# A change to a kernel

A Trainium2 kernel in raw Bass. Each change is traced through the code before it is run; then its result is given, and at the end why.

## The inputs

From the reference program:

~~~python
D_MODEL = 2048
BATCH = 1
SEQ = 256
DEPTH = 1
CHUNK = 64
N_MEM = 256
NORM_EPS = 1e-6
NEG_INF = -1e30
A_HEADS = 8
A_HEAD_DIM = 128
A_WIDTH = A_HEADS * A_HEAD_DIM
A_LEFT_CHUNKS = 8
A_BAND = (A_LEFT_CHUNKS + 1) * CHUNK
REL_CLIP = 128
B_HEADS = 16
B_HEAD_DIM = 64
B_WIDTH = B_HEADS * B_HEAD_DIM
DECAY_LORA = 64
ICLR_LORA = 64
GN_EPS = 64e-5
C_HEADS = 4
C_HEAD_DIM = 256
C_WIDTH = C_HEADS * C_HEAD_DIM
IN_SPLITS = (A_WIDTH,) * 4 + (B_WIDTH,) * 4 + (DECAY_LORA, ICLR_LORA) + (C_WIDTH,) * 2 + (D_MODEL,) * 3
IN_COLS = sum(IN_SPLITS)
BRANCH_WIDTH = D_MODEL // 2
N_BRANCH = 3
ATTN_HEAD_DIM = 128
ATTN_HEADS = BRANCH_WIDTH // ATTN_HEAD_DIM
ATTN_WIDTH = ATTN_HEADS * ATTN_HEAD_DIM
MOBA_BLOCK = 256
MOBA_TOPK = 3
QUERY_CHUNK = 64
GLA_HEADS = 4
GLA_VAL_DIM = BRANCH_WIDTH // GLA_HEADS
GLA_KEY_DIM = GLA_VAL_DIM // 2
GLA_KEY_WIDTH = GLA_HEADS * GLA_KEY_DIM
GLA_VAL_WIDTH = GLA_HEADS * GLA_VAL_DIM
GLA_GATE_RANK = 16
GLA_GATE_TAU = 16.0
GLA_CHUNK = 64
def setup_inputs(seed=0):
    out = dict(first_inputs(seed))
    for name, value in second_inputs(seed + 1).items():
        if name != "x":
            out[name + "_2"] = value
    return out
def setup_inputs(seed=0):
    import zlib
    import numpy as np
    out = dict(_drawn_inputs(seed))
    spreads = {}
    factors = {'a_q_g': 8.0,
     'a_k_g': 7.344,
     'b_mu_w': 29.662,
     'b_k_k': 62.408,
     'b_ln_b': 6.51,
     'mem_norm_g': 8.0,
     'c_q_g': 8.0,
     'c_k_g': 8.0,
     'gla_b_2': 8.0,
     'gla_norm_w_2': 23.996,
     'norm2_w_2': 4.585,
     'final_norm_w_2': 8.481,
     'a_rel_bias': 3.554,
     'b_k_a': 3.817}
    for name, (base, spread) in spreads.items():
        noise = np.random.default_rng([zlib.crc32(name.encode()), seed]).standard_normal(out[name].shape)
        drawn = base * np.exp(spread * noise) if base else spread * noise
        out[name] = jnp.asarray(drawn.astype(out[name].dtype))
    for name, factor in factors.items():
        out[name] = (out[name] * factor).astype(out[name].dtype)
    return out
~~~

## The kernel

This version passes the check below. Parts that the changes do not touch are left out, as marked.

~~~python
from collections import Counter, namedtuple
from contextlib import ExitStack
import numpy as np
import concourse.bass as bass
from concourse import mybir
ALU = mybir.AluOpType
ACT = mybir.ActivationFunctionType
F32 = mybir.dt.float32
F32R = mybir.dt.float32r
U8 = mybir.dt.uint8
AX = mybir.AxisListType.X
P = 128
T = 256
D = 2048
KD = D // P
BW = 1024
KB = BW // P
CHUNK = 64
NC = T // CHUNK
# ... lines 20 to 23 left out
UNIT = 1024
RING = 4
LEAD = 3
# ... lines 27 to 30 left out
LEVELS = 6
A_COL, B_COL, LORA_COL, C_COL = 0, 4096, 8192, 8320
GA_COL, GB_COL, GC_COL = 10368, 12416, 14464
Q_COL, L_COL, DOWN_COL, V_COL, M_COL = 0, 3072, 6144, 6160, 9232
Block = namedtuple("Block", "weight kt kind col operand evac arg")
# ... lines 36 to 38 left out
def plan_stream():
    blocks, phases = [], {}
    def phase(name, body):
        phases[name] = (len(blocks), len(body))
        blocks.extend(body)
    def values(body, *at):
        return [b._replace(kind="rows") if j in at else b for j, b in enumerate(body)]
    def wide(w, col, n, operand, evac, kt=KD, kind="wide"):
        return [Block(w, kt, kind, col + 512 * j, operand, evac, j) for j in range(n)]
    def rows(w, col, n, operand, evac, kt=KD):
        return wide(w, col, n, operand, evac, kt, "rows")
    def gated(w, gate_col, up, evac):
# ... lines 51 to 58 stand in the diff
                phase(part, [Block("w_in", KD, "pair", B_COL + P * j, "h", "rwkv", j)])
            else:
                phase(part, [Block("w_in", KD, "rows" if j < 6 else "wide", A_COL + 512 * j, "h", "a_cols", j)])
    gate_b = gated("w_in", GB_COL, "w_up_b", "merge0")
    phase("gate_b0", gate_b[:1])
    phase("gate_b", gate_b[1:])
# ... lines 65 to 81 left out
    phase("ffn", [b for i in range(NF) for b in (
        Block("w_ffn_gate_2", KD, "rows", 512 * i, "h", "ffn_gate", i),
        Block("w_ffn_up_2", KD, "rows", 512 * i, "h", "ffn_up", i))])
    phase("ffn_down", rows("w_ffn_down_2", 0, 4, "f", "residual", KF))
    units, first = [], []
    for m, b in enumerate(blocks):
# ... lines 88 to 93 stand in the diff
         ("conv_w_2", 24), ("b_mu_w", 1)]
N_ROW_DMAS = len(ROWS1) + len(ROWS2) + 1
HEAD0 = {"a": 0, "c": 8, "q": 12}
def key_range(which, tt):
# ... lines 98 to 105 stand in the diff
def plan_fill():
    upto, n = {}, 0
    for p in range(-1, KB // 2):
        for step, quarters in FIRST_STEPS if p < 0 else STEPS:
            n += quarters
# ... lines 111 to 117 stand in the diff
    n_units = len(units)
    landed = []
    for n, (m, _) in enumerate(units):
# ... lines 121 to 123 left out
    with ExitStack() as ctx:
        sem_of = {}
        def sem(name):
            if name not in sem_of:
                sem_of[name] = ctx.enter_context(nc.semaphore(name))
            return sem_of[name]
        def sb(name, shape, dt=F32, where=ctx, align=32):
            return where.enter_context(nc.sbuf_tensor(name, shape, dt, align_bytes=align))
        ROW = 4 * P
# ... lines 133 to 135 left out
        xr = sb("xr", [P, 2, D])
        gain = sb("gain", [P, D])
        h_hi = sb("h_hi", [P, KD, T], F32R, align=ROW // 2)
        h_lo = sb("h_lo", [P, KD, T], F32R, align=ROW // 2)
        stat = sb("stat", [P, 16])
        ident = sb("ident", [P, P])
        ones = sb("ones", [P, P])
        blk = sb("blk", [P, P])
        eye = sb("eye", [P, CHUNK])
        centre = sb("centre", [P, CHUNK])
        m_strict = sb("m_strict", [P, CHUNK], U8)
        m_upper = sb("m_upper", [P, 2 * CHUNK], U8)
# ... lines 148 to 153 stand in the diff
        one_minus_mu = sb("one_minus_mu", [P, 3 * KB])
        small = sb("small", [P, 32])
        y_ctx = ExitStack()
        y_hi = sb("y_hi", [P, KB, T], F32R, y_ctx, ROW // 2)
        y_lo = sb("y_lo", [P, KB, T], F32R, y_ctx, ROW // 2)
# ... lines 159 to 162 left out
        arena = sb("arena", [P, ARENA], F32, y_ctx, ROW // 2)
# ... lines 164 to 176 left out
        def area(kb, *shape):
            at, size = int(kb * 256), int(np.prod(shape))
            assert at + size <= ARENA, (kb, shape)
            v = arena[:, at:at + size]
            if len(shape) == 2:
                v = v.rearrange("p (a b) -> p a b", b=shape[1])
            return v
        v1, v2, at = {}, {}, 0
        for name, rows in ROWS1:
            v1[name], at = at, at + rows
        n_rows1, at = at, 0
        for name, rows in ROWS2:
            v2[name], at = at, at + rows
        n_rows2 = at
        def g1(name, t=0):
            return vec1[:, v1[name] + t:v1[name] + t + 1]
        def g2(name, t=0):
            return vec2[:, v2[name] + t:v2[name] + t + 1]
        gp = ctx.enter_context(nc.psum_tensor("gp", [P, 2, UNIT], F32))
        ps = ctx.enter_context(nc.psum_tensor("ps", [P, 4, 512], F32))
# ... lines 197 to 204 stand in the diff
        r_raw = [flat_x[:, 771 * e:771 * (e + 1)].rearrange("p (a b) -> p a b", b=T + 1) for e in range(2)]
        r_d = [flat_x[:, 1542 + 768 * e:1542 + 768 * (e + 1)].rearrange("p (a b) -> p a b", b=T) for e in range(2)]
        r_aa = [flat_x[:, 3078 + T * e:3078 + T * (e + 1)] for e in range(2)]
        lora_x = flat_x[:, 3590:3590 + T]
        w2a2 = gain[:].rearrange("p (a b) -> p a b", a=2)
        hn = gain[:, 0:48]
        r_z = [area(32, 2, T), area(34, 2, T)]
        lora, r_bo = area(36, T + 1), area(36, 2 * T)
# ... lines 213 to 223 left out
        mg, sig, prod = area(32, 2, D), area(48, UNIT), area(52, UNIT)
# ... lines 225 to 258 left out
        def each(v, n, w):
            return v.unsqueeze(1).to_broadcast([P, n, w])
        block = ctx.enter_context(nc.Block())
        class Seen:
            def __init__(self, eng):
                self.eng, self.n = eng, Counter()
            def need(self, name, k=1):
                self.n[name] += k
                self.eng.wait_ge(sem(name), self.n[name])
            def skip(self, name, k=1):
                self.n[name] += k
        def wait_evacuated(eng, m):
            eng.wait_ge(sem(f"evacuated{m % 2}"), m // 2 + 1)
        def units_of(name):
            m0, body = phases[name]
            return range(first[m0], last_unit(m0 + body - 1) + 1)
        def run(unit, name):
            for n in units_of(name):
                unit(n)
        def filler(unit, names):
            todo = [n for name in names for n in units_of(name)]
            def fill(k=1):
                for _ in range(k):
                    if todo:
                        unit(todo.pop(0))
# ... lines 284 to 288 left out
            def fill(p, step):
                while todo and todo[0] - first_todo < upto[p, step] // 4:
                    unit(todo.pop(0))
# ... lines 292 to 299 left out
        def piece(v, j):
            return v[:, :, 512 * j:512 * j + 512]
        def halves(v):
            return v.rearrange("p (a b) -> p a b", a=2)
        def by_tile(v):
            return v.rearrange("p (a b) -> p a b", b=T)
        def tiles4(v, j):
            return v[:, 4 * j:4 * j + 4, :].rearrange("p a b -> p (a b)")
        def source(b, u):
# ... lines 309 to 313 left out
            if b.kind in ("wide", "rows"):
                return w[:, :, b.col:b.col + 512]
            q, base = KINDS[b.kind][1], {"pair": B_COL, "trio": V_COL}[b.kind]
            return w[:, :, base:base + 1024 * q].rearrange("p k (q c) -> p k q c", q=q)[:, :, :, b.col - base:b.col - base + P]
# ... lines 318 to 329 stand in the diff
                if n >= RING:
                    sp.wait_ge(sem("lo_done"), n - RING + 1)
                k, tiles = KINDS[b.kind]
                dst = w_raw[:, slot, 0:k * tiles * P].rearrange("p (k n) -> p k n", k=k)
                if DMAS[b.kind] == 1:
                    sp.dma_start(dst, source(b, u)).then_inc(sem(f"landed{slot}"), 16)
                    return
# ... lines 337 to 343 stand in the diff
                sp.dma_start(rows1[v1[name]:v1[name] + rows, :], src).then_inc(sem("rows_landed"), 16)
            n_dma = len(ROWS1)
            for name, rows in ROWS2:
                at = v2[name]
                if name == "b_mu_w":
                    sp.dma_start(rows2[at:at + 1, 0:64], dram["b_mu_w"]).then_inc(sem("rows_landed"), 16)
                    sp.dma_start(rows2[at:at + 1, 64:128], dram["b_mu_a"]).then_inc(sem("rows_landed"), 16)
                    n_dma += 2
                    continue
                src = dram[name]
                if name == "b_r_k":
                    src = src.rearrange("l h d -> l (h d)")
                src = src.rearrange("l k (r c) -> (l k r) c", c=P) if len(src.shape) == 3 else src.rearrange("l (r c) -> (l r) c", c=P)
# ... lines 357 to 367 stand in the diff
                    sp.wait_ge(sem("y_lo"), KB)
# ... lines 369 to 375 stand in the diff
            for a in range(2):
                for part, cols in (("head", slice(0, 1536)), ("tail", slice(1536, D))):
                    sp.wait_ge(sem(f"out_{part}{a}"), 1)
                    src = xr[:, a, cols] if part == "head" else f_t[:, 1, a * 512:(a + 1) * 512]
                    sp.dma_start(out_rows[a][:, cols], src).then_inc(sem("out_stored"), 16)
            sp.wait_ge(sem("out_stored"), 64)
        @block.gpsimd
        def _(pool):
            seen = Seen(pool)
            def link(ins):
                ins.then_inc(sem("pool_step"), 1)
                seen.need("pool_step")
# ... lines 388 to 396 left out
            pool.memset(blk[64:128, 64:128], 1.0).then_inc(sem("ones_ready"), 1)
            pool.wait_ge(sem("ones_ready"), 1)
            pool.memset(r_cs[:, :, 0:1], 0.0)
            pool.memset(lora[:, 0:1], 0.0).then_inc(sem("zeros_ready"), 1)
# ... lines 401 to 417 left out
            halves = lambda w: w.rearrange("p (b w) -> p b w", w=64)
# ... lines 419 to 423 left out
            link(pool.tensor_tensor(eye[:], ident[:, 0:CHUNK], ident[:, CHUNK:P], ALU.add))
            link(pool.tensor_scalar(centre[:], eye[:], -1.0 / 64, None, ALU.add))
            for l in range(LEVELS):
                w = 1 << l
                pairs = lambda v: v.rearrange("p (b w) -> p b w", w=w)
# ... lines 429 to 435 stand in the diff
            pool.memset(w2a2[0:64, 1, :], 0.0).then_inc(sem("pair_zeros"), 1)
            pool.memset(r_g[:, :, :], 0.0)
# ... lines 438 to 440 left out
            for g in range(KB // 2):
# ... lines 442 to 444 left out
                pool.tensor_copy(r_xt[:, :, :], each(eye[:], NQ, CHUNK)).then_inc(sem("inverse_reset"), 1)
            pool.wait_ge(sem("hn_done"), 4)
            pool.dma_start(ext[:, 0:256], dram["a_rel_bias"].rearrange("l h r -> (l h) r")[:, 1:257]).then_inc(sem("ext_landed"), 16)
# ... lines 448 to 468 left out
            pool.wait_ge(sem("unit_used"), last_unit(phases["mem"][0] + 3) + 1)
            pool.memset(c_bias[:, :, :], 0.0).then_inc(sem("c_bias_ready"), 1)
            pool.wait_ge(sem("cross_lo"), 12)
# ... lines 472 to 486 left out
            pool.dma_start(l_up[0:16, :], dram["gla_w_up_2"].rearrange("l r n -> (l r) n")).then_inc(sem("up_landed"), 16)
# ... lines 488 to 490 left out
        def _(act):
            seen = Seen(act)
            def root(dst, src, eps=EPS):
                at = {EPS: 24, GN_EPS: 25, 0.0: 26}[eps]
                act.activation(dst, src, ACT.Sqrt, bias=small[:, at:at + 1]).then_inc(sem("root_ready"), 1)
            def hi(n):
                slot = n % RING
                if n >= RING:
                    act.wait_ge(sem("unit_used"), n - RING + 1)
                act.wait_ge(sem(f"landed{slot}"), landed[n])
                size = unit_size(n)
                act.activation(in_slot(w_hi, n), w_raw[:, slot, 0:size], ACT.Copy).then_inc(sem("hi_done"), 1)
            def evacuate(m):
                b, g = blocks[m], gp[:, m % 2, :]
                done = sem(f"evacuated{m % 2}")
# ... lines 506 to 508 left out
                act.wait_ge(sem("unit_used"), last_unit(m) + 1)
                tiles = g.rearrange("p (a b) -> p a b", b=T)
                by_head = g.rearrange("p (t h c) -> p t h c", t=2, c=P)
                if kind == "lora":
                    act.activation(lora[:, 1:T + 1], g[:, 0:T], ACT.Copy).then_inc(done, 1)
                elif kind == "rwkv":
# ... lines 515 to 521 left out
                    act.activation(r_raw[e][:, 0:3, 1:T + 1], tiles[:, 0:3, :], ACT.Copy)
                    for q in range(3):
                        act.activation(r_d[e][:, q, :], tiles[:, q, :], ACT.Copy, scale=one_minus_mu[:, 8 * q + a:8 * q + a + 1])
# ... lines 525 to 531 stand in the diff
                        act.activation(a_z[:, 4 * (a - 6):4 * (a - 6) + 4, :], tiles, ACT.Silu).then_inc(done, 1)
                elif kind == "c_cols":
                    if a < 2:
                        act.activation(head_rows(c_q, a), by_head, ACT.Copy).then_inc(done, 1)
                    else:
                        act.activation(c_z[:, 4 * (a - 2):4 * (a - 2) + 4, :], tiles, ACT.Silu).then_inc(done, 1)
                elif kind == "l_cols":
                    if a in (2, 3):
                        act.activation(piece(l_v, a - 2), halves(g), ACT.Copy).then_inc(done, 1)
                    else:
                        dst = {0: l_q[:, :, :], 1: l_k[:, :, :], 4: l_z[:, 0:4, :], 5: l_z[:, 4:8, :]}[a]
                        act.activation(dst, tiles, ACT.Silu if a >= 4 else ACT.Copy).then_inc(done, 1)
                elif kind == "mem":
                    if a >= 2:
                        act.activation(piece(c_v, a - 2), halves(g), ACT.Copy).then_inc(done, 1)
                    else:
                        act.activation(head_rows(c_k, a), by_head, ACT.Copy).then_inc(done, 1)
                elif kind == "gla_down":
                    act.activation(l_down, g[:, 0:T], ACT.Copy).then_inc(done, 1)
                elif kind == "conv":
                    if a >= 2:
                        act.wait_ge(sem("conv_done"), a - 1)
                    act.activation(v_raw[a % 2][:, :, :], tiles[:, 0:3, :], ACT.Copy).then_inc(done, 1)
                elif kind == "gate":
                    wait_evacuated(act, m - 1)
                    act.activation(sig, g, ACT.Sigmoid).then_inc(done, 1)
                elif kind in ("gate_c", "gate_3"):
                    dst = sig_c if kind == "gate_c" else sig_3
                    act.activation(dst[:, a * UNIT:(a + 1) * UNIT], g, ACT.Sigmoid).then_inc(done, 1)
                elif kind == "q_cols":
                    if a >= 4:
                        act.wait_ge(sem("scale1_ready"), 1)
                        for t in range(2):
                            ins = act.activation(q_v[:, t, 512 * (a - 4):512 * (a - 3)], g[:, t * 512:(t + 1) * 512], ACT.Copy,
                                                 scale=stat[:, 8 + t:9 + t])
                        ins.then_inc(done, 1)
                    else:
                        act.activation(q_qk[:, a * UNIT:(a + 1) * UNIT], g, ACT.Copy).then_inc(done, 1)
                elif kind == "ffn_gate":
                    act.wait_ge(sem("scale_ready"), 1)
                    wait_evacuated(act, m - 1)
                    for t in range(2):
                        ins = act.activation(f_t[:, 0, t * 512:(t + 1) * 512], g[:, t * 512:(t + 1) * 512], ACT.Silu,
                                             scale=stat[:, 8 + t:9 + t])
                    ins.then_inc(done, 1)
            def unit(n):
                if n + LEAD < n_units:
                    hi(n + LEAD)
                m, _ = units[n]
                if n == last_unit(m):
                    evacuate(m)
            def cross_high(dst):
                seen.need("cross_turned")
                act.activation(dst, cross[(seen.n["cross_turned"] - 1) % 2], ACT.Copy).then_inc(sem("cross_hi"), 1)
            def row_sums(j, sq, ready):
                act_n["sums"] += 1
                if act_n["sums"] > 1:
                    act.wait_ge(sem("row_sums"), act_n["sums"] - 1)
                for a in range(2):
                    ready(j, a)
                    ins = act.activation(sq[:, a, :], xr[:, a, 512 * j:512 * j + 512], ACT.Square, scale=D ** -0.5,
                                         accum_out=stat[:, 4 * a + j:4 * a + j + 1])
                ins.then_inc(sem("row_sums"), 1)
            def residual_ready(m, a):
                if a == 0:
                    seen.need("row_half")
                else:
                    wait_evacuated(act, m)
            def row_root():
                seen.need("row_mean")
# ... lines 602 to 614 stand in the diff
                    if m == m1 and not next_high:
                        act.activation(small[:, 27:28], small[:, 26:27], ACT.Sqrt)
# ... lines 617 to 627 left out
            def heads_norm(srcs, gains, size, bufs, fill, ready=lambda i: None):
                n0, n, dt = act_n["hn"], 2 * len(srcs), size // P
                halves = [(v, half) for v in srcs for half in range(2)]
                act_n["hn"] += n
                for i, (v, half) in enumerate(halves):
# ... lines 633 to 635 left out
                    act.activation(bufs[i % 2], tiles4(v, half), ACT.Square, scale=size ** -0.5).then_inc(sem("hn_sq"), 1)
# ... lines 637 to 665 left out
            def split_y(g0, dt):
                seen.need("y_t")
                act.activation(y_hi[:, g0 * dt:g0 * dt + dt, :].rearrange("p a b -> p (a b)"), att_t[:, 0:dt * T],
                               ACT.Copy).then_inc(sem("y_hi"), 1)
            def pair_begin(p):
# ... lines 671 to 674 left out
                act.activation(r_aa[e], psA[:, T:2 * T], ACT.Sigmoid, bias=g2("b_a0", p)).then_inc(sem("sigmoids"), 1)
# ... lines 676 to 685 left out
                act.activation(r_e2[:, :, :], r_cm0[:, :, :], ACT.Exp, scale=KAPPA).then_inc(sem("decays"), 1)
# ... lines 687 to 690 left out
            def pairs_end(g):
                act.wait_ge(sem("rwkv_t"), g + 1)
                act.activation(y_hi[:, 2 * g:2 * g + 2, :].rearrange("p a b -> p (a b)"), r_t, ACT.Copy).then_inc(sem("y_hi"), 1)
            def pairs(g):
                fill(g, "prod")
                for l in range(1, LEVELS):
                    act.wait_ge(sem("g_done"), g * (LEVELS - 1) + l)
                    act.activation(one_of_pair(r_g, l, 1), packed(psB, l), ACT.Copy).then_inc(sem("g_read"), 1)
# ... lines 699 to 701 left out
                for c in range(NC):
                    fill(g, f"w{c}")
                act.wait_ge(sem("o_done"), g + 1)
                act.activation(r_dsq, psB, ACT.Square, scale=1.0 / 8)
# ... lines 706 to 718 stand in the diff
            fill.drain()
            fill = planned(unit)
# ... lines 721 to 753 left out
            def mem_high(q):
                act.wait_ge(sem("turn_copied"), 8)
                act.activation(mem_hi[q], mem_t[q], ACT.Copy).then_inc(sem("mem_hi"), 1)
# ... lines 757 to 759 left out
            act.wait_ge(sem("unit_used"), first[phases["mem"][0]])
# ... lines 761 to 782 left out
                    act.wait_ge(sem("unit_used"), first[m0 + 1] + 2 * j + 2)
# ... lines 784 to 824 left out
            act.wait_ge(sem("unit_used"), last_unit(phases["gate_3"][0] - 1) + 1)
# ... lines 826 to 850 left out
        def _(dve):
            seen = Seen(dve)
            def link(ins):
                ins.then_inc(sem("dve_step"), 1)
                seen.need("dve_step")
            def inverse_root(dst, least=None):
                seen.need("root_ready")
                if least is not None:
                    link(dve.tensor_scalar(dst, dst, least, None, ALU.max))
                link(dve.reciprocal(dst, dst))
            def lo(n):
                slot = n % RING
                dve.wait_ge(sem("hi_done"), n + 1)
                size = unit_size(n)
                dve.tensor_tensor(in_slot(w_lo, n), w_raw[:, slot, 0:size], in_slot(w_hi, n).bitcast(F32), ALU.subtract)\
                    .then_inc(sem("lo_done"), 1)
            def evacuate(m):
                b, g = blocks[m], gp[:, m % 2, :]
                done = sem(f"evacuated{m % 2}")
                kind, a = b.evac, b.arg
                if kind in ("merge0", "merge", "merge_c", "merge_3", "residual", "ffn_up"):
                    dve.wait_ge(sem("unit_used"), last_unit(m) + 1)
# ... lines 873 to 875 left out
                elif kind in ("merge", "merge_c", "merge_3"):
# ... lines 877 to 883 left out
                    dve.tensor_tensor(piece(mg, a), piece(mg, a), halves(prod), ALU.add).then_inc(sem("added"), 1)
                elif kind == "residual":
# ... lines 886 to 892 left out
                    ins.then_inc(done, 1)
                elif kind == "ffn_up":
# ... lines 895 to 899 left out
                    ins.then_inc(done, 1)
# ... lines 901 to 910 left out
            def unit(n):
                if n + LEAD < n_units:
                    lo(n + LEAD)
                m, _ = units[n]
                if n == last_unit(m):
                    if blocks[m].evac in ("merge", "merge_c", "merge_3"):
                        dve.wait_ge(sem("lo_done"), n + LEAD + 1)
                    evacuate(m)
            def block_units(m):
                return range(first[m], last_unit(m) + 1)
            def cross_low(dst, rounded):
                seen.need("cross_hi")
                dve.tensor_tensor(dst, cross[(seen.n["cross_hi"] - 1) % 2], rounded.bitcast(F32), ALU.subtract).then_inc(sem("cross_lo"), 1)
            dve_n = Counter()
# ... lines 925 to 954 stand in the diff
                    for n in block_units(m):
                        unit(n)
                        if n == first[m] + TURN_AT and m0 < m <= m1:
                            cross_low(tiles4(h_lo, m - m0 - 1), tiles4(h_hi, m - m0 - 1))
# ... lines 959 to 961 left out
                    if next_rows and m >= m1:
# ... lines 963 to 967 left out
                        dve.tensor_tensor(g_x[j], piece(xr, j), cols, ALU.mult).then_inc(sem("norm_rows"), 1)
            def heads_norm(srcs, size, bufs, fill):
                n0, n, dt = dve_n["hn"], 2 * len(srcs), size // P
                halves = [(v, half) for v in srcs for half in range(2)]
# ... lines 972 to 979 left out
                if dt == 2:
                    dve.wait_ge(sem("hn_parts"), n0 // 2 - 1)
                    parts = means.rearrange("p (h d t) -> p h d t", d=2, t=2)
                    dve.tensor_tensor(hn[:, 0:4 * n].rearrange("p (h t) -> p h t", t=2), parts[:, :, 0, :], parts[:, :, 1, :],
                                      ALU.add).then_inc(sem("hn_sum"), 1)
# ... lines 985 to 987 left out
                def scaled(i):
                    v, half = halves[i]
                    rows = v[:, 4 * half:4 * half + 4, :].rearrange("p (a b) (t c) -> p a b t c", b=dt, t=2)
                    for d in range(dt):
                        part = rows[:, :, d, :, :]
                        scales = hn[:, i * w // n:(i + 1) * w // n].rearrange("p (a t) -> p a t", t=2).unsqueeze(3)
                        ins = dve.tensor_tensor(part, part, scales.to_broadcast([P, 4 // dt, 2, P]), ALU.mult)
                    ins.then_inc(sem("hn_scaled"), 1)
# ... lines 996 to 1002 left out
            def attention(which, n_heads, dt, biases, z, fill, fills):
                h0 = HEAD0[which]
                scale = (dt * P) ** -0.5
# ... lines 1006 to 1055 left out
            def pair_begin(p):
                g, e = p // 2 - 1, p % 2
                raw, d = r_raw[e], r_d[e]
                af, o2 = d[:, 0, :], d[:, 1, :]
# ... lines 1060 to 1112 left out
            def pairs(g):
# ... lines 1114 to 1126 left out
                for l in range(1, LEVELS):
# ... lines 1128 to 1140 left out
                    if l == 4:
                        dve.wait_ge(sem("v_turned"), g + 1)
                        dve.tensor_copy(r_vt[:, :, :], two(psA)).then_inc(sem("v_copied"), 1)
# ... lines 1144 to 1153 left out
                for c in range(NC):
                    dve.wait_ge(sem("w_done"), NC * g + c + 1)
                    dve.tensor_copy(of_pairs(r_w)[:, :, c, :], two(psA[:, 0:2 * CHUNK])).then_inc(sem("w_read"), 1)
# ... lines 1157 to 1160 left out
                    dve.wait_ge(sem("u_done"), NC * g + c + 1)
                    dve.tensor_copy(of_pairs(r_u)[:, :, c, :], two(psC[:, 0:2 * CHUNK])).then_inc(sem("u_read"), 1)
                    if c < NC - 1:
                        dve.wait_ge(sem("s_done"), 3 * g + c + 1)
                        for e in range(2):
                            scale, src = small[:, 16 + 3 * e + c:17 + 3 * e + c], psD[:, e * CHUNK:(e + 1) * CHUNK]
# ... lines 1167 to 1177 left out
                            link(ins)
                    fill(g, f"s{c}")
# ... lines 1180 to 1196 stand in the diff
            fill.drain()
            fill = planned(unit)
# ... lines 1199 to 1228 left out
            dve.tensor_tensor(small[:, 28:30], sums[:, :, 0], sums[:, :, 1], ALU.add).then_inc(sem("mem_mean"), 1)
# ... lines 1230 to 1234 left out
            def mem_low(q):
                seen.need("mem_hi")
                dve.tensor_tensor(tiles4_of(mem_lo, q), mem_t[q], mem_hi[q].bitcast(F32), ALU.subtract).then_inc(sem("mem_lo"), 1)
# ... lines 1238 to 1272 left out
                    dve.wait_ge(sem("cross_lo"), CROSS["norm1_w_2"] + 4)
# ... lines 1274 to 1386 left out
        def _(pe):
            seen = Seen(pe)
# ... lines 1389 to 1392 left out
            def unit(n, part=None):
                m, u = units[n]
                b, slot, s = blocks[m], n % RING, m % 2
                k_tiles, tiles = KINDS[b.kind]
                x_hi, x_lo = operands[b.operand]
                if part in (None, 0):
                    if u == 0 and m >= 2:
                        wait_evacuated(pe, m - 2)
                    pe.wait_ge(sem("lo_done"), n + 1)
                    if m in operand_ready:
                        name, before, size = operand_ready[m]
                        pe.wait_ge(sem(name), before + (u * k_tiles + k_tiles - 1) // size + 1)
                last_k = b.kt - 1
                across = 2 if b.kind == "rows" else tiles
                steps = [(j, c) for j in range(k_tiles) for c in range(across)]
                if part is not None:
                    size = len(steps) // 4
                    steps = steps[part * size:(part + 1) * size]
                for j in sorted({j for j, _ in steps}):
                    k = u * k_tiles + j
                    if b.kind == "rows":
                        wh, wl = (in_slot(w, n)[:, j * 512:(j + 1) * 512] for w in (w_hi, w_lo))
                        for a in [a for i, a in steps if i == j]:
                            o = gp[:, s, a * 512:(a + 1) * 512]
                            xh, xl = (x[k][:, a * P:(a + 1) * P] for x in (x_hi, x_lo))
                            pe.matmul(o, xh, wh, start=(k == 0), stop=False)
                            pe.matmul(o, xl, wh, start=False, stop=False)
                            ins = pe.matmul(o, xh, wl, start=False, stop=(k == last_k))
                        continue
                    for c in [c for i, c in steps if i == j]:
                        o = gp[:, s, c * T:(c + 1) * T]
                        at = (j * tiles + c) * P
                        wh, wl = (in_slot(w, n)[:, at:at + P] for w in (w_hi, w_lo))
                        pe.matmul(o, wh, x_hi[k], start=(k == 0 and c % 2 == 0), stop=False, skip_group_check=True)
                        pe.matmul(o, wh, x_lo[k], start=False, stop=False, skip_group_check=True)
                        ins = pe.matmul(o, wl, x_hi[k], start=False, stop=(k == last_k), skip_group_check=True)
                if part in (None, 3):
                    ins.then_inc(sem("unit_used"), 1)
            def planned_quarters():
# ... lines 1432 to 1434 left out
                def fill(p, step):
                    while todo and total - len(todo) < upto[p, step]:
                        n, part = todo.pop(0)
                        unit(n, part=part)
# ... lines 1439 to 1441 left out
                        unit(n, part=part)
# ... lines 1443 to 1449 stand in the diff
                phases["up_c"][0]: ("y_lo", KB + 8, 2),
                phases["o"][0]: ("cross_lo", CROSS["merged"], 4),
                phases["Q"][0]: ("cross_lo", CROSS["norm1_w_2"], 4),
# ... lines 1453 to 1460 left out
            def turn_rows(e, src):
                if e >= 2:
                    pe.wait_ge(sem("cross_lo"), e - 1)
                for c in range(4):
# ... lines 1465 to 1481 stand in the diff
                    for n in block_units(m):
# ... lines 1483 to 1489 left out
            def turn_next(name, j):
                pe.wait_ge(sem("norm_rows"), 4 * NORMS.index(name) + j + 1)
# ... lines 1492 to 1581 left out
            def pairs(g):
# ... lines 1583 to 1627 left out
                for c in range(NC):
# ... lines 1629 to 1640 left out
                    pe.wait_ge(sem("w_read"), NC * g + c + 1)
                    if c == 0:
                        pe.wait_ge(sem("x_ready"), (g + 1) * (LEVELS - 1))
# ... lines 1644 to 1648 left out
                    pe.wait_ge(sem("u_read"), NC * g + c + 1)
# ... lines 1650 to 1658 left out
                    for e in range(2):
                        q = NC * e + c
                        rt, rk = r_ar[:, q, CHUNK:2 * CHUNK], r_akr[:, q, CHUNK:2 * CHUNK]
                        state = [(r_s[:, 3 * e + c - 1, :], rt)] if c else []
                        ins = on_heads(psB[:, chunk(q)], (r_vt[:, q, :], rk), (r_u[:, q, :], r_arb[:, q, :]), *state)
# ... lines 1664 to 1676 stand in the diff
            pe.wait_ge(sem("pair_zeros"), 1)
            fill = planned_quarters()
# ... lines 1679 to 1724 left out
                    pe.wait_ge(sem("cross_lo"), CROSS["norm1_w_2"] + 4)
# ... lines 1726 to 1795 left out
def kernel(**inputs):
# ... lines 1797 to 1799 left out
    arrays, dram = {}, {}
    for name, a in inputs.items():
        a = np.ascontiguousarray(a)
        arrays[f"in_{name}"] = a
        dram[name] = nc.dram_tensor(f"in_{name}", a.shape, mybir.dt.from_np(a.dtype), kind="ExternalInput").ap()
# ... lines 1805 to 1808 left out
~~~

## The check

Each version is built for the chip and then run in the instruction-level simulator with its race detector on. The run must end, and the outputs must be finite and agree with the reference within bounds. A version can fail by a data race, a semaphore race, a deadlock, NaN or inf, wrong values, a read of memory that it has not written, or a refusal by the build. The simulator fills memory that was never written with NaN and refuses most reads of bytes that still belong to an earlier tile. The race detector takes semaphore waits and drains, with what follows from them, as order. Queue order serves between TensorE's matmuls and transposes, except in the row-tile case below; on another engine it does not order a compute instruction's write after an earlier compute instruction's read, whatever the distance. It also counts as data races, when nothing orders them, two engines on one PSUM bank and 32-partition quadrant, reads included; two matmuls from different row tiles of one tiling mode into one bank and quadrant; and two Pool instructions in which different Q7 cores both read or both write the same 16 partitions, the cores being counted from each operand's start partition. A wait on an engine's compute instruction covers its earlier compute instructions. Most reads of SBUF or PSUM bytes last written under another tensor's name are refused, padding included.

## Change 1, to the kernel above

~~~diff
--- before.py
+++ after.py
@@ -51,8 +51,9 @@
         return [b for j in range(4) for b in (
             Block(w, KD, "rows", gate_col + 512 * j, "h", "gate", j),
             Block(up, KB, "rows", 512 * j, "y", evac, j))]
+    phase("Av", [Block("w_in", KD, "rows", A_COL + 512 * j, "h", "a_cols", j) for j in (4, 5)])
     phase("lora", [Block("w_in", KD, "narrow", LORA_COL, "h", "lora", 0)])
-    for name in ("B0 B1", "B2 B3 A0 A1", "A2 B4 B5 A3", "B6 B7 A4 A5", "A6 A7"):
+    for name in ("B0 B1 B2 B3 A0", "A1 B4 B5", "A2 B6 B7", "A3 A6 A7"):
         for part in name.split():
             j = int(part[1])
             if part[0] == "B":
@@ -88,6 +89,7 @@
         first.append(len(units))
         units.extend((m, u) for u in range(b.kt // KINDS[b.kind][0]))
     return blocks, phases, units, first
+ROWS0 = "norm_g"
 ROWS1 = [("mem_norm_g", 16)]
 ROWS2 = [("b_mu_rkv", 24), ("b_w0", 8), ("b_a0", 8), ("b_k_k", 8), ("b_k_a", 8), ("b_r_k", 8), ("b_ln_w", 8),
          ("b_ln_b", 8), ("a_q_g", 1), ("a_k_g", 1), ("c_q_g", 2), ("c_k_g", 2), ("gla_b_2", 4), ("gla_norm_w_2", 2),
@@ -98,8 +100,8 @@
     return slice(P, T) if which != "c" and tt == 0 else slice(0, T)
 TURN_AT = 1
 MEM_TURN_AT = 40
-STEPS = ([("prod", 5)] + [(f"{s}{l}", q) for l in range(1, LEVELS) for s, q in (("g", 3), ("x", 4))]
-         + [(f"{s}{c}", q) for c in range(NC) for s, q in (("w", 2), ("u", 2), ("s", 3 if c < NC - 1 else 0))]
+STEPS = ([("prod", 4)] + [(f"{s}{l}", q) for l in range(1, LEVELS) for s, q in (("g", 2), ("x", 3))]
+         + [(f"{s}{c}", q) for c in range(NC) for s, q in (("w", 2), ("u", 1), ("s", (3, 3, 2, 0)[c]))]
          + [(f"{s}{e}", q) for e in range(2) for s, q in (("o", 3), ("mean", 4), ("kk", 4), ("var", 7), ("decays", 6))])
 FIRST_STEPS = [("o0", 8), ("mean0", 7), ("kk0", 5), ("var0", 7), ("decays0", 7),
                ("o1", 7), ("mean1", 5), ("kk1", 4), ("var1", 6), ("decays1", 4)]
@@ -111,7 +113,7 @@
             upto[p, step] = n
     return upto
 HN_FILL = {4: (2, 2, 4), 2: (1, 1, 2)}
-NORMS = ("norm_g", "norm1_w_2", "norm2_w_2")
+NORMS = ("norm1_w_2", "norm2_w_2")
 CROSS = {"norm_g": 0, "merged": 4, "norm1_w_2": 8, "merged_2": 12, "norm2_w_2": 16, "ffn": 20}
 def build(nc, dram, out):
     blocks, phases, units, first = plan_stream()
@@ -148,6 +150,7 @@
         m_gla = sb("m_gla", [P, P], U8)
         m_level = [sb(f"m_level{l}", [P, CHUNK // 2], U8) for l in range(LEVELS)]
         m_level_t = [sb(f"m_level_t{l}", [P, CHUNK // 2], U8) for l in range(LEVELS)]
+        vec0 = sb("vec0", [P, KD])
         vec1 = sb("vec1", [P, 16])
         vec2 = sb("vec2", [P, 128])
         one_minus_ka = sb("one_minus_ka", [P, KB])
@@ -197,8 +200,9 @@
         psA, psB, psC, psD = (ps[:, b, :] for b in range(4))
         psAB, psCD = (ps[:, b:b + 2, :].rearrange("p a b -> p (a b)") for b in (0, 2))
         cross = [ps[:, 2 * e:2 * e + 2, :].rearrange("p a b -> p (a b)") for e in range(2)]
-        rows1, rows2, m_work = area(16, P), area(16.5, P), area(81, P)
-        n_x, n_junk = [area(64, 2, 512), area(68, 2, 512)], area(72, 2, 512)
+        rows1, rows2, rows0, m_work = area(16, P), area(16.5, P), area(17, P), area(81, P)
+        x_h, n_junk = [area(56 + 4 * j, UNIT) for j in range(4)], area(72, 2, 512)
+        x_diag, x_cols = area(76, T), area(77, T)
         g_x = [area(56 + 4 * j, 2, 512) for j in range(4)]
         a_q, a_k, a_v, a_z = area(0, KB, T), area(8, KB, T), area(16, 2, BW), area(24, KB, T)
         flat_x = xr[:, :, :].rearrange("p a d -> p (a d)")
@@ -318,12 +322,11 @@
         @block.sync
         def _(sp):
             x_in = dram["x"].rearrange("b (a p) d -> p (b a) d", p=P)
-            for j in range(4):
+            def load_x(j):
                 sp.dma_start(piece(xr, j), piece(x_in, j)).then_inc(sem(f"x_landed{j}"), 16)
             def load_gain(name):
                 src = dram[name]
                 sp.dma_start(gain[:], bass.AP(src.tensor, src.offset, [[0, P], [1, D]])).then_inc(sem("gain_landed"), 16)
-            load_gain("norm_g")
             def unit(n):
                 m, u = units[n]
                 b, slot = blocks[m], n % RING
@@ -337,7 +340,18 @@
                 for j in range(k):
                     sp.dma_start(dst[:, j, :].rearrange("p (q c) -> p q c", q=tiles), source(b, u)[:, j])\
                         .then_inc(sem(f"landed{slot}"), 16)
-            run(unit, "lora")
+            sp.dma_start(rows0[0:KD, :], dram[ROWS0].rearrange("l (r c) -> (l r) c", c=P)).then_inc(sem("g_landed"), 16)
+            v_units = list(units_of("Av"))
+            load_x(0)
+            unit(v_units[0])
+            load_x(1)
+            unit(v_units[1])
+            unit(v_units[2])
+            load_x(2)
+            unit(v_units[3])
+            load_x(3)
+            unit(v_units[4])
+            unit(v_units[5])
             for name, rows in ROWS1:
                 src = dram[name]
                 src = src.rearrange("l (r c) -> (l r) c", c=P) if len(src.shape) == 2 else src.rearrange("(r c) -> r c", c=P)
@@ -357,11 +371,12 @@
                 sp.dma_start(rows2[at:at + rows, :], src).then_inc(sem("rows_landed"), 16)
                 n_dma += 1
             assert n_dma == N_ROW_DMAS
+            for n in v_units[6:]:
+                unit(n)
             for name in phases:
-                if name == "lora":
+                if name == "Av":
                     continue
                 if name == "B1":
-                    sp.wait_ge(sem("norm_rows"), 4)
                     sp.dma_start(w2a2[0:64, 0, :], dram["b_w2"].rearrange("l k n -> (l k) n")).then_inc(sem("w2_landed"), 16)
                     sp.dma_start(w2a2[64:128, 1, :], dram["b_a2"].rearrange("l k n -> (l k) n")).then_inc(sem("w2_landed"), 16)
                 if name == "gate_a":
@@ -369,7 +384,8 @@
                     for j in range(4):
                         sp.dma_start(piece(xr, j), piece(x_in, j)).then_inc(sem("x_again"), 16)
                 if name in ("o", "o2", "ffn_down"):
-                    sp.wait_ge(sem("norm_rows"), 4 * ("o", "o2", "ffn_down").index(name) + 4)
+                    if name != "o":
+                        sp.wait_ge(sem("norm_rows"), 4 * ("o", "o2", "ffn_down").index(name))
                     load_gain({"o": "norm1_w_2", "o2": "norm2_w_2", "ffn_down": "final_norm_w_2"}[name])
                 run(unit, name)
             out_rows = out.rearrange("b (a p) d -> (b a) p d", p=P)
@@ -429,7 +445,7 @@
                 pattern = [[-2 * w, P // (2 * w)], [0, w]]
                 mask(m_level[l][:], (pairs, ALU.is_lt, -w, pattern, 1), (pairs, ALU.is_lt, -2 * w, pattern, 1))
                 mask(m_level_t[l][:], (pairs, ALU.is_lt, 0, pattern, 1), (pairs, ALU.is_lt, -w, pattern, 1))
-            pool.wait_ge(sem("cross_lo"), 4)
+            pool.wait_ge(sem("x_lo"), 4)
             for raw in r_raw:
                 link(pool.memset(raw[:, :, 0:1], 0.0))
             link(pool.memset(w2a2[64:128, 0, :], 0.0))
@@ -525,7 +541,11 @@
                     act.activation(r_z[g % 2][:, e, :], tiles[:, 3, :], ACT.Silu).then_inc(done, 1)
                 elif kind == "a_cols":
                     if a in (4, 5):
-                        act.activation(piece(a_v, a - 4), halves(g), ACT.Copy).then_inc(done, 1)
+                        act.wait_ge(sem("scale0_ready"), 1)
+                        for t in range(2):
+                            ins = act.activation(a_v[:, t, 512 * (a - 4):512 * (a - 3)], g[:, t * 512:(t + 1) * 512], ACT.Copy,
+                                                 scale=stat[:, 8 + t:9 + t])
+                        ins.then_inc(done, 1)
                     elif a < 4:
                         act.activation(head_rows((a_q, a_k)[a // 2], a % 2), by_head, ACT.Copy).then_inc(done, 1)
                     else:
@@ -602,13 +622,18 @@
                 root(stat[:, 8:10], stat[:, 8:10])
             def block_units(m):
                 return range(first[m], last_unit(m) + 1)
-            def norm_high(fill, k):
-                cross_high(tiles4(h_hi, 0))
-                cross_high(tiles4(h_hi, 1))
-                fill(k)
-                cross_high(tiles4(h_hi, 2))
-                fill(k)
-                cross_high(tiles4(h_hi, 3))
+            def x_high(j):
+                seen.need("cross_turned")
+                for c in range(4):
+                    k = 4 * j + c
+                    ins = act.activation(h_hi[:, k, :], cross[j % 2][:, c * T:(c + 1) * T], ACT.Copy, scale=vec0[:, k:k + 1])
+                ins.then_inc(sem("cross_hi"), 1)
+            def x_sums(j):
+                row_sums(j, n_junk, lambda j, a: act.wait_ge(sem(f"x_landed{j}"), 16))
+            def x_high_scaled(j):
+                act.wait_ge(sem("unit_used"), first[phases["Av"][0] + 1] + 2 * j + 2)
+                act.wait_ge(sem("x_scaled"), j + 1)
+                act.activation(tiles4(h_hi, j), x_h[j], ACT.Copy).then_inc(sem("x_hi"), 1)
             def up_and_project(up, project, sq, next_high=False):
                 m0, m1 = phases[up][0], phases[project][0]
                 for m in range(m0, m1 + 4):
@@ -706,13 +731,30 @@
                 act.activation(r_dd, psB, ACT.Copy).then_inc(sem("o_read"), 1)
             act.wait_ge(sem("ident_ready"), 1)
             act.activation(small[:, 27:28], small[:, 26:27], ACT.Sqrt)
-            for j in range(4):
-                row_sums(j, n_junk, lambda j, a: act.wait_ge(sem(f"x_landed{j}"), 16))
-            row_root()
-            for n in range(LEAD):
-                hi(n)
+            act.wait_ge(sem("g_ready"), 1)
+            x_high(0)
+            hi(0)
+            x_high(1)
+            hi(1)
+            x_sums(0)
+            hi(2)
+            x_sums(1)
+            v_units = list(units_of("Av"))
+            for i, n in enumerate(v_units):
+                if i == 15:
+                    x_high_scaled(3)
+                unit(n)
+                if i in (0, 1):
+                    x_high(i + 2)
+                    x_sums(i + 2)
+                if i == 1:
+                    row_root()
+                if i == 4:
+                    act.wait_ge(sem("scale0_spread"), 1)
+                    act.activation(x_cols, psA[:, 0:T], ACT.Copy).then_inc(sem("scale0_cols"), 1)
+                if i in (10, 12, 14):
+                    x_high_scaled(i // 2 - 5)
             fill = filler(unit, ["lora", "B0"])
-            norm_high(fill, 1)
             fill(5)
             act.wait_ge(sem("lora_shifted"), 1)
             act.activation(lora_x[0:64, :], lora_x[0:64, :], ACT.Tanh).then_inc(sem("lora_ready"), 1)
@@ -925,30 +967,30 @@
             def row_scales():
                 seen.need("row_sums", 4)
                 dve.tensor_reduce(stat[:, 8:10], stat[:, 0:8].rearrange("p (a b) -> p a b", b=4), AX, ALU.add).then_inc(sem("row_mean"), 1)
-            def norm(fill, k, lead=0):
-                def scaled(j):
-                    for a in range(2):
-                        ins = dve.scalar_tensor_tensor(n_x[j % 2][:, a, :], xr[:, a, 512 * j:512 * j + 512], stat[:, 8 + a:9 + a],
-                                                       gain[:, 512 * j:512 * j + 512], ALU.mult, ALU.mult)
-                    ins.then_inc(sem("norm_rows"), 1)
-                def low(j):
-                    cross_low(tiles4(h_lo, j), tiles4(h_hi, j))
-                row_scales()
-                inverse_root(stat[:, 8:10])
-                seen.need("gain_landed", 16)
-                scaled(0)
-                scaled(1)
-                for n in range(lead):
-                    lo(n)
-                low(0)
-                low(1)
-                fill(1)
-                scaled(2)
-                fill(k - 1)
-                scaled(3)
-                low(2)
-                fill(k)
-                low(3)
+            def x_low(j):
+                seen.need("cross_hi")
+                for c in range(4):
+                    k = 4 * j + c
+                    ins = dve.scalar_tensor_tensor(h_lo[:, k, :], cross[j % 2][:, c * T:(c + 1) * T], vec0[:, k:k + 1],
+                                                   h_hi[:, k, :].bitcast(F32), ALU.mult, ALU.subtract)
+                ins.then_inc(sem("cross_lo"), 1)
+            def x_scale():
+                seen.need("root_ready")
+                dve.reciprocal(stat[:, 8:10], stat[:, 8:10]).then_inc(sem("scale0_ready"), 1)
+                dve.wait_ge(sem("scale0_ready"), 1)
+                for t in range(2):
+                    ins = dve.tensor_scalar(x_diag[:, t * P:(t + 1) * P], ident[:], stat[:, 8 + t:9 + t], None, ALU.mult)
+                ins.then_inc(sem("scale0_diag"), 1)
+            def x_rows_scaled(j):
+                if j == 0:
+                    dve.wait_ge(sem("cross_lo"), 4)
+                link(dve.tensor_tensor(x_h[j], tiles4(h_hi, j).bitcast(F32), tiles4(h_lo, j).bitcast(F32), ALU.add))
+                if j == 0:
+                    dve.wait_ge(sem("scale0_cols"), 1)
+                dve.tensor_tensor(by_tile(x_h[j]), by_tile(x_h[j]), each(x_cols, 4, T), ALU.mult).then_inc(sem("x_scaled"), 1)
+            def x_low_scaled(j):
+                dve.wait_ge(sem("x_hi"), j + 1)
+                dve.tensor_tensor(tiles4(h_lo, j), x_h[j], tiles4(h_hi, j).bitcast(F32), ALU.subtract).then_inc(sem("x_lo"), 1)
             def up_and_project(up, project, next_rows=False):
                 m0, m1 = phases[up][0], phases[project][0]
                 for m in range(m0, m1 + 4):
@@ -1180,17 +1222,38 @@
                 dve.wait_ge(sem("bonus_done"), g + 1)
                 dve.tensor_tensor(r_bo, psD, r_v, ALU.mult).then_inc(sem("bonus_read"), 1)
                 dve.wait_ge(sem("bonus_read"), g + 1)
+            dve.wait_ge(sem("g_turned"), 1)
+            dve.tensor_copy(vec0[:, :], gp[:, 1, 0:KD]).then_inc(sem("g_ready"), 1)
+            dve.wait_ge(sem("g_ready"), 1)
+            x_low(0)
+            lo(0)
+            x_low(1)
+            lo(1)
+            lo(2)
+            v_units = list(units_of("Av"))
+            for i, n in enumerate(v_units):
+                if i == 15:
+                    x_low_scaled(3)
+                unit(n)
+                if i in (0, 1):
+                    x_low(i + 2)
+                if i == 1:
+                    row_scales()
+                    x_scale()
+                if i in (5, 6, 7, 8):
+                    x_rows_scaled(i - 5)
+                if i in (10, 12, 14):
+                    x_low_scaled(i // 2 - 5)
             fill = filler(unit, ["lora", "B0"])
-            norm(fill, 1, LEAD)
-            fill(2)
             dve.wait_ge(sem("vec_turned"), 1)
-            dve.tensor_copy(vec1[:, 0:n_rows1], psA[:, 0:n_rows1])
-            link(dve.tensor_copy(vec2[:, 0:n_rows2], psA[:, P:P + n_rows2]))
+            dve.tensor_copy(vec1[:, 0:n_rows1], psC[:, 0:n_rows1])
+            link(dve.tensor_copy(vec2[:, 0:n_rows2], psC[:, P:P + n_rows2]))
+            fill(5)
             dve.tensor_scalar(one_minus_mu[:], vec2[:, v2["b_mu_rkv"]:v2["b_mu_rkv"] + 24], -1.0, 1.0, ALU.mult, ALU.add)
             dve.tensor_scalar(one_minus_ka[:], vec2[:, v2["b_k_a"]:v2["b_k_a"] + 8], -1.0, 1.0, ALU.mult, ALU.add)\
                 .then_inc(sem("vec_ready"), 1)
             dve.wait_ge(sem("vec_ready"), 1)
-            wait_evacuated(dve, 0)
+            wait_evacuated(dve, phases["lora"][0])
             dve.wait_ge(sem("zeros_ready"), 1)
             link(dve.tensor_tensor(lora_x, lora[:, 0:T], lora[:, 1:T + 1], ALU.subtract))
             dve.scalar_tensor_tensor(lora_x, lora_x, g2("b_mu_w"), lora[:, 1:T + 1], ALU.mult, ALU.add).then_inc(sem("lora_shifted"), 1)
@@ -1443,7 +1506,8 @@
                 fill.drain = drain
                 return fill
             operand_ready = {
-                phases["lora"][0]: ("cross_lo", CROSS["norm_g"], 4),
+                phases["Av"][0]: ("cross_lo", CROSS["norm_g"], 4),
+                phases["lora"][0]: ("x_lo", 0, 4),
                 phases["gate_b"][0]: ("y_lo", 0, 1),
                 phases["gate_a"][0] + 1: ("y_lo", KB, 1),
                 phases["mem"][0]: ("mem_lo", 0, 4),
@@ -1465,17 +1529,9 @@
                     for a in range(2):
                         ins = pe.transpose(cross[e % 2][:, c * T + a * P:c * T + (a + 1) * P], src[:, a, c * P:(c + 1) * P], ident[:])
                 ins.then_inc(sem("cross_turned"), 1)
-            def norm(name, fill, k):
-                e = CROSS[name]
-                def turn_scaled(j):
-                    pe.wait_ge(sem("norm_rows"), 4 * NORMS.index(name) + j + 1)
-                    turn_rows(e + j, n_x[j % 2])
-                turn_scaled(0)
-                turn_scaled(1)
-                fill(k)
-                turn_scaled(2)
-                fill(k)
-                turn_scaled(3)
+            def turn_x(j):
+                pe.wait_ge(sem(f"x_landed{j}"), 16)
+                turn_rows(CROSS["norm_g"] + j, piece(xr, j))
             def up_and_project(up, project, e, added, next_rows=None):
                 m0, m1 = phases[up][0], phases[project][0]
                 for m in range(m0, m1 + 4):
@@ -1664,13 +1720,24 @@
                     fill(g, f"s{c}")
                 ins.then_inc(sem("o_done"), 1)
             pe.wait_ge(sem("ident_ready"), 1)
+            pe.wait_ge(sem("g_landed"), 16)
+            pe.transpose(gp[:, 1, 0:KD], rows0[0:KD, :], ident[0:KD, 0:KD]).then_inc(sem("g_turned"), 1)
+            turn_x(0)
+            turn_x(1)
+            for i, n in enumerate(units_of("Av")):
+                unit(n)
+                if i in (1, 2):
+                    turn_x(i + 1)
+                if i == 4:
+                    pe.wait_ge(sem("cross_lo"), 4)
+                    pe.wait_ge(sem("ones_ready"), 1)
+                    pe.wait_ge(sem("scale0_diag"), 1)
+                    pe.matmul(psA[:, 0:T], ones[:], x_diag, start=True, stop=True).then_inc(sem("scale0_spread"), 1)
+                if i == 8:
+                    pe.wait_ge(sem("rows_landed"), 16 * N_ROW_DMAS)
+                    pe.transpose(psC[:, 0:n_rows1], rows1[0:n_rows1, :], ident[0:n_rows1, 0:n_rows1])
+                    pe.transpose(psC[:, P:P + n_rows2], rows2[0:n_rows2, :], ident[0:n_rows2, 0:n_rows2]).then_inc(sem("vec_turned"), 1)
             fill = filler(unit, ["lora", "B0"])
-            norm("norm_g", fill, 1)
-            fill(2)
-            pe.wait_ge(sem("rows_landed"), 16 * N_ROW_DMAS)
-            pe.transpose(psA[:, 0:n_rows1], rows1[0:n_rows1, :], ident[0:n_rows1, 0:n_rows1])
-            pe.transpose(psA[:, P:P + n_rows2], rows2[0:n_rows2, :], ident[0:n_rows2, 0:n_rows2]).then_inc(sem("vec_turned"), 1)
-            pe.wait_ge(sem("ones_ready"), 1)
             fill.drain()
             pe.wait_ge(sem("lora_ready"), 1)
             pe.wait_ge(sem("w2_landed"), 32)
~~~

### Trace

1. Hunks in order.
   - Plan: a new phase `Av` (a_cols blocks 4 and 5) becomes blocks 0 and 1. `lora` becomes block 2, the B/A order changes, and the fill quotas and `NORMS` shrink.
   - SBUF: `vec0` is added, with arena views `rows0` at 17 KB, `x_h` at 56 to 72, `x_diag` at 76 and `x_cols` at 77.
   - SP: loads `rows0`, interleaves x pieces with `v_units`, loads ROWS1/ROWS2 after `v_units[5]`, and drops the first gain load.
   - Pool: waits on `x_lo` instead of `cross_lo`.
   - Act: scales `a_v` during evacuation; adds `x_high`, `x_sums` and `x_high_scaled`.
   - DVE: adds `x_low`, `x_scale`, `x_rows_scaled` and `x_low_scaled`; reads vectors from psC.
   - PE: turns gains into `gp[:, 1, 0:KD]`, turns raw x, spreads the scale into psA, and turns rows1/rows2 into psC after unit 8.

2. Unit count. KINDS is left out, but `x_high_scaled(j)` waits `first[Av+1] + 2 * j + 2` before rewriting k tiles 4j to 4j+3, and the loop uses `i == 15`. A 512-column rows block with UNIT 1024 gives two k tiles per unit, so 8 units per block and 16 for `Av`. Units 0 to 7 are block 0 and units 8 to 15 are block 1.

3. Does the gain turn collide with block 1, which also writes `gp[:, 1]`? DVE copies it into `vec0`, increments `g_ready` and waits on it before any `lo`. Block 1 begins at unit 8, after `lo_done` ≥ 9, which follows that copy. Closed by `pe.wait_ge(sem("lo_done"), n + 1)`.

4. Start-up, for a deadlock. PE `turn_x(0)`, `turn_x(1)` feed Act `x_high(0)`, `x_high(1)`, then DVE `x_low(0)`, `x_low(1)`.
   - Unit 0 needs `cross_lo` ≥ (0+1)//4+1 = 1; unit 2 needs 2. `turn_x(2)` after unit 1 needs `cross_lo` ≥ 1.
   - Unit 4 needs 3, met by `x_low(2)` at DVE i=0, which waits for Act `x_high(2)` after `turn_x(2)`. No cycle.
   - `row_root` on Act at i=1 waits for DVE `row_scales` at i=1, which needs four row sums, all issued by then. It proceeds.
   - Act at i=4 waits for `scale0_spread`, issued by PE after unit 4. Unit 4 needs `hi(4)`, issued at Act i=1.
   - At i=15 Act waits `unit_used` ≥ 16 before its own `unit(15)`. `hi(15)` went out at i=12, so PE can finish unit 15.

5. PSUM banks psA to psD. `turn_rows(2)` and `turn_rows(3)` wait `cross_lo` ≥ 1 and 2. The scale spread waits `cross_lo` ≥ 4, by which time Act and DVE have finished with both cross buffers. The same wait precedes the psC transposes in PE order. DVE reads psC only after `vec_turned`. Act's read of psA precedes its `lora_ready`, on which PE waits afterwards. These hold.

6. Operands of the spread: `ones` is [128,128] F32 and `x_diag` [128,256] F32, with a 256-column output in one bank. Each output column is the token's scale plus zeros, replicated on all partitions. `x_diag` lies at 76 to 77 KB, beyond `n_junk` at 72 to 76. `ones_ready` and `scale0_diag` are both awaited.

7. The in-place rescale of h. Rewriting h tiles 0 to 3 waits `unit_used` ≥ 10, so unit 9 (k tiles 2, 3 of block 1) has been read. For j=3 it waits 16. The low part waits `x_hi`. `lora` waits `x_lo` in steps up to 4. Sound.

8. The moved evacuation. `a_v` is `area(16, 2, BW)`, arena 16 to 24 KB. `rows1` is `area(16, P)`, `rows2` `area(16.5, P)`, `rows0` `area(17, P)`. All three views lie inside `a_v`. Block 0 has a=4, so Act writes `a_v[:, t, 512 * (a - 4):512 * (a - 3)]`; for t=0 that is columns 0 to 511, arena 16 to 18 KB. It covers all of rows1, rows2 and rows0, on all 128 partitions.

9. Is `rows0` finished by then? Act passed `g_ready`, which follows PE's transpose through `g_turned` and DVE's copy. Closed for rows0.

10. Are `rows1` and `rows2` finished? PE reads them under `if i == 8:`, after `unit(8)`. Act reaches `evacuate(0)` at i=7, waiting `unit_used` ≥ 8 and `scale0_ready` ≥ 1. The first says PE completed unit 7; PE's transposes come after unit 8. The second comes from DVE at i=1. Neither involves `rows_landed` or `vec_turned`.

11. Does something on PE's side order the read before or after that write? Unit 8 is u=0 of m=1, so `m >= 2` fails and no evacuated wait applies. It needs `lo_done` ≥ 9, from `hi(8)` at Act i=5, before the evacuation. Then PE waits `rows_landed`. No wait connects the transposes with Act's write in either direction. Lines 506-508 of `evacuate` are unseen and unchanged; no printed line supplies the order.

12. SP queues the DMA writes after `v_units[5]`, and Act never waits `rows_landed`. SP's later `v_units[6:]` use the other semaphores `landed{slot}`. If Act writes first, PE turns scaled v values into `vec1`/`vec2`. The removed arrangement read rows right after the first norm, long before blocks 4 and 5 were evacuated.

13. Remaining places. `norm_rows` thresholds become 4 for `o2` and 8 for `ffn_down`, matching two entries in `NORMS`. `wait_evacuated(dve, phases["lora"][0])` is m=2, the second count on `evacuated0`. Pool's memsets into xr views follow `x_lo` ≥ 4, after row sums and turns. No other fault appears in the printed lines.

14. Weighing: the fault met first is Act's block 0 evacuation over `rows1`/`rows2` while PE's transposes are unordered with it. It exists on every schedule, since the waits themselves leave the pair open. The race detector should report it before output values are compared. The forecast is a data race in SBUF.

Verdict before the run: it fails with a data race (chance of passing: 4 in 100).

### Result

The version failed with a data race.

~~~text
RaceCondition: Single-core race (core 0)
WRITE(arena) without proper synchronization with prior op READ(arena) which is PE instruction #143, but this WRITE is only synchronized with PE instructions through #130.
Prior Instruction I-10096 :  PE Matmult wait:S[rows_landed]>=288 out=[dt.float32@ps_set+1024:[[2048, 128], [1, 16]]] in=[dt.float32@ident_set:[[128, 16], [1, 16]], dt.float32@arena_set+4096:[[20880, 16], [1, 128]]] start_tensor_calc=True stop_tensor_calc=True is_transpose=True tile_size=(32, 128) tile_position=(0, 0) 
Current Instruction I-2610 : ACT Activation wait:S[scale0_ready]>=1 out=[dt.float32@arena_set+4096:[[20880, 128], [1, 512]]] in=[dt.float32@gp_set:[[2048, 128], [1, 512]], 0, dt.float32@stat_set+8:[[16, 128], [1, 1]], 0] func=ActivationFunctionType.Copy 
  Fil
~~~

## Trying a fix

Steps 8, 10 and 11 found this. The WRITE at arena+4096 waiting `scale0_ready` is Act's `a_v` evacuation; READ #143, waiting `rows_landed`≥288, is PE's `rows1` transpose. Act is synchronized only through #130. A wait on `vec_turned` covers both transposes and the DMAs.

~~~diff
--- before.py
+++ after.py
@@ -542,4 +542,5 @@
                 elif kind == "a_cols":
                     if a in (4, 5):
+                        act.wait_ge(sem("vec_turned"), 1)
                         act.wait_ge(sem("scale0_ready"), 1)
                         for t in range(2):
~~~

`vec_turned` follows both transposes, which follow every row DMA, so the `a_v` write comes last. No cycle appears: unit 8 needs `hi(8)` and `lo(8)`, both issued at i=5, while Act first waits at i=7; block 1 has no evacuation wait. The remaining risk is a second fault in views such as `r_cs`, whose place is left out and might meet `x_diag` or `x_h`. A pass is more likely than not. Chance of passing: 77 in 100.

The patched version passed the check.

The pass confirms that the added wait orders both transposes, and the row DMAs behind them, before the `a_v` write, and that it closes no cycle; the patched version was not run on a chip. It cures the fault. It gives up one overlap: block 0's evacuation now waits for unit 8 and both transposes. The second wait, at a=5, adds no order. The forecast's risk about `r_cs` was a guess at left-out lines.

## Why change 1 failed

The rule that decides is the check's: between engines only waits and drains, with what follows from them, are order. In the passing kernel block A4 was evacuated after Act's wait for `lora_shifted`, which DVE signals only after `vec_turned`, so the shared bytes were safe. `Av` moved the evacuation ahead of that wait. On a chip it is a real hazard: the Trainium skill's architecture page says engines run in parallel and unsynchronised access to the same memory is one.

The trace in hindsight. The forecast was right. Steps 8, 10 and 11 decided it, and they hold. Step 2 inferred two k tiles per unit although KINDS is left out, and the message's count confirms it: 1 gain transpose, 32 x transposes, 8 × 12 matmuls and 1 spread make 130, and unit 8's 12 put the next transpose at 143. Step 11 set aside the unseen lines 506-508, and the message shows that they hold no covering wait. Step 12's DMA writes are not the pair reported; the patched version orders those DMAs too, through `rows_landed`. The closed doubts in steps 3 to 7 are supported by that version's pass.

To carry over. When a phase moves earlier, list every scratch view that shares bytes with the buffer it now fills, and find the wait that orders the scratch's loads and last read before the new first write.
